# Rescheduling of the weight splits, convolution taps and attention steps from the second block's input projection through its output projection

A Trainium2 kernel in raw Bass, reviewed for correctness before it was run.

## The reference

~~~python
import jax, jax.numpy as jnp
from jax import lax
import numpy as np
import math
D_MODEL = 1024
BATCH = 1
SEQ = 256
DEPTH = 1
PLE_DIM = 256
CONV_WIDTH = D_MODEL // 2
CONV_HEADS = 8
CONV_K = 3
SGU_WIDTH = D_MODEL // 2
SGU_HEADS = 8
SGU_HEAD_DIM = SGU_WIDTH // SGU_HEADS
CHUNK = 128
MIX_WIDTH = CONV_WIDTH + SGU_WIDTH
IN_PROJ_WIDTH = 3 * CONV_WIDTH + 2 * SGU_WIDTH
N_GROUPS = 4
EXPERTS_PER_GROUP = 8
TOP_K_INNER = 2
D_EXPERT = D_MODEL // 2
EPS = 1e-6
def rmsnorm(x, g):
    xf = x.astype(jnp.float32)
    y = xf * lax.rsqrt(jnp.mean(xf * xf, axis=-1, keepdims=True) + EPS)
    return (y * g.astype(jnp.float32)).astype(x.dtype)
def layernorm(x, g):
    xf = x.astype(jnp.float32)
    mu = jnp.mean(xf, axis=-1, keepdims=True)
    xc = xf - mu
    y = xc * lax.rsqrt(jnp.mean(xc * xc, axis=-1, keepdims=True) + EPS)
    return (y * g.astype(jnp.float32)).astype(x.dtype)
def short_conv_mixer(b_gate, c_gate, x_in, w_conv):
    seq = x_in.shape[1]
    z = c_gate * x_in
    zp = jnp.pad(z, ((0, 0), (CONV_K - 1, 0), (0, 0)))
    conv = sum(zp[:, k:k + seq, :] * w_conv[k] for k in range(CONV_K))
    return b_gate * conv
def sgu_mixer(u, v, g_sgu, w_spatial, b_spatial):
    bsz, seq, _ = v.shape
    v = layernorm(v, g_sgu)
    vc = v.reshape(bsz, seq // CHUNK, CHUNK, SGU_HEADS, SGU_HEAD_DIM)
    causal = jnp.tril(jnp.ones((CHUNK, CHUNK), dtype=bool))
    ws = jnp.where(causal[None], w_spatial, jnp.zeros_like(w_spatial))
    mixed = jnp.einsum('hts,bcshd->bcthd', ws, vc) + b_spatial.T[None, None, :, :, None]
    return u * mixed.reshape(bsz, seq, SGU_WIDTH)
def hierarchical_moe(h, w_group, b_group, w_router, b_router, w_gate, w_up, w_down):
    bsz, seq, d = h.shape
    t = h.reshape(bsz * seq, d)
    g_logits = (t @ w_group).astype(jnp.float32) + b_group.astype(jnp.float32)
    g_prob = jax.nn.softmax(g_logits, axis=-1)
    g_w, g_idx = lax.top_k(g_prob, 1)
    e_logits = jnp.einsum('td,gde->tge', t, w_router).astype(jnp.float32) + b_router.astype(jnp.float32)
    e_sel = jnp.take_along_axis(e_logits, g_idx[:, :, None], axis=1)[:, 0]
    e_val, e_idx = lax.top_k(e_sel, TOP_K_INNER)
    e_w = jax.nn.softmax(e_val, axis=-1) * g_w
    inner = jnp.sum(jax.nn.one_hot(e_idx, EXPERTS_PER_GROUP, dtype=jnp.float32) * e_w[..., None], axis=1)
    comb = (jax.nn.one_hot(g_idx[:, 0], N_GROUPS, dtype=jnp.float32)[:, :, None]
            * inner[:, None, :]).astype(h.dtype)
    y = jnp.zeros_like(t)
    for g in range(N_GROUPS):
        a = jnp.einsum('td,edf->tef', t, w_gate[g])
        b = jnp.einsum('td,edf->tef', t, w_up[g])
        hid = jax.nn.silu(a) * b * comb[:, g, :, None]
        y = y + jnp.einsum('tef,efd->td', hid, w_down[g])
    return y.reshape(bsz, seq, d)
def first_inputs(seed: int = 0) -> dict:
    key = jax.random.key(seed)
    ks = jax.random.split(key, 24)
    f32 = jnp.float32
    n = lambda k, shape, scale: jax.random.normal(k, shape, f32) * scale
    gain = lambda k, shape: 1.0 + 0.05 * jax.random.normal(k, shape, f32)
    L, G, E = DEPTH, N_GROUPS, EXPERTS_PER_GROUP
    return {
        "x": n(ks[0], (BATCH, SEQ, D_MODEL), 1.0),
        "p": n(ks[1], (DEPTH, BATCH, SEQ, PLE_DIM), 1.0),
        "g_mix": gain(ks[2], (L, D_MODEL)),
        "w_in": n(ks[3], (L, D_MODEL, IN_PROJ_WIDTH), D_MODEL ** -0.5),
        "w_conv": n(ks[4], (L, CONV_K, CONV_WIDTH), CONV_K ** -0.5),
        "g_sgu": gain(ks[5], (L, SGU_WIDTH)),
        "w_spatial": n(ks[6], (L, SGU_HEADS, CHUNK, CHUNK), CHUNK ** -0.5),
        "b_spatial": 1.0 + n(ks[7], (L, SGU_HEADS, CHUNK), 0.1),
        "w_out": n(ks[8], (L, MIX_WIDTH, D_MODEL), MIX_WIDTH ** -0.5),
        "g_ffn": gain(ks[9], (L, D_MODEL)),
        "w_group": n(ks[10], (L, D_MODEL, G), D_MODEL ** -0.5),
        "b_group": n(ks[11], (L, G), 0.01),
        "w_router": n(ks[12], (L, G, D_MODEL, E), D_MODEL ** -0.5),
        "b_router": n(ks[13], (L, G, E), 0.01),
        "w_gate": n(ks[14], (L, G, E, D_MODEL, D_EXPERT), D_MODEL ** -0.5),
        "w_up": n(ks[15], (L, G, E, D_MODEL, D_EXPERT), D_MODEL ** -0.5),
        "w_down": n(ks[16], (L, G, E, D_EXPERT, D_MODEL), D_EXPERT ** -0.5),
        "g_ple": gain(ks[17], (L, D_MODEL)),
        "w_ple_gate": n(ks[18], (L, D_MODEL, D_MODEL), D_MODEL ** -0.5),
        "w_ple_proj": n(ks[19], (L, PLE_DIM, D_MODEL), PLE_DIM ** -0.5),
        "g_final": gain(ks[20], (D_MODEL,)),
    }
def first_block(x, p, g_mix, w_in, w_conv, g_sgu, w_spatial, b_spatial, w_out, g_ffn,
              w_group, b_group, w_router, b_router, w_gate, w_up, w_down,
              g_ple, w_ple_gate, w_ple_proj, g_final):
    splits = [CONV_WIDTH, 2 * CONV_WIDTH, 3 * CONV_WIDTH, 3 * CONV_WIDTH + SGU_WIDTH]
    for i in range(DEPTH):
        h = rmsnorm(x, g_mix[i])
        z = h @ w_in[i]
        b_gate, c_gate, x_in, u, v = jnp.split(z, splits, axis=-1)
        y_conv = short_conv_mixer(b_gate, c_gate, x_in, w_conv[i])
        y_sgu = sgu_mixer(jax.nn.gelu(u), jax.nn.gelu(v), g_sgu[i],
                          w_spatial[i], b_spatial[i])
        x = x + jnp.concatenate([y_conv, y_sgu], axis=-1) @ w_out[i]
        x = x + hierarchical_moe(rmsnorm(x, g_ffn[i]), w_group[i], b_group[i], w_router[i],
                                 b_router[i], w_gate[i], w_up[i], w_down[i])
        gate = jax.nn.sigmoid(rmsnorm(x, g_ple[i]) @ w_ple_gate[i])
        x = x + gate * (p[i] @ w_ple_proj[i])
    return rmsnorm(x, g_final)
CHUNK_2 = 64
CONV_DIM = D_MODEL // 2
CONV_WIDTH_2 = 31
N_HEADS = 8
HEAD_DIM = 64
ATT_DIM = N_HEADS * HEAD_DIM
QBLOCK = 128
D_FF = ((8 * D_MODEL + 3 * 256 - 1) // (3 * 256)) * 256
IN_COLS = 2 * CONV_DIM + 3 * ATT_DIM + 2 * D_MODEL
def rmsnorm_2(x, g):
    xf = x.astype(jnp.float32)
    y = xf * lax.rsqrt(jnp.mean(xf * xf, axis=-1, keepdims=True) + EPS)
    return (y * g.astype(jnp.float32)).astype(x.dtype)
def layernorm_2(x, g, b):
    xf = x.astype(jnp.float32)
    mu = jnp.mean(xf, axis=-1, keepdims=True)
    var = jnp.mean(jnp.square(xf - mu), axis=-1, keepdims=True)
    y = (xf - mu) * lax.rsqrt(var + EPS)
    return (y * g.astype(jnp.float32) + b.astype(jnp.float32)).astype(x.dtype)
def causal_depthwise_conv(u, w, b):
    k, c = w.shape
    up = jnp.pad(u, ((0, 0), (k - 1, 0), (0, 0)))
    y = lax.conv_general_dilated(
        up, w[:, None, :].astype(u.dtype), window_strides=(1,), padding='VALID',
        dimension_numbers=('NWC', 'WIO', 'NWC'), feature_group_count=c)
    return y + b.astype(u.dtype)
def stick_breaking_attention(q, k, v):
    s_len = q.shape[1]
    scale = 1.0 / math.sqrt(q.shape[-1])
    outs = []
    for i in range(s_len // QBLOCK):
        q0 = i * QBLOCK
        q1 = q0 + QBLOCK
        qb = q[:, q0:q1].astype(jnp.float32)
        kb = k[:, :q1].astype(jnp.float32)
        vb = v[:, :q1].astype(jnp.float32)
        z = jnp.einsum('bqhd,bkhd->bhqk', qb, kb) * scale
        t_idx = q0 + jnp.arange(QBLOCK)[:, None]
        s_idx = jnp.arange(q1)[None, :]
        mask = s_idx < t_idx
        log_1m = jnp.where(mask, jax.nn.log_sigmoid(-z), 0.0)
        rev_excl = lax.cumsum(log_1m, axis=3, reverse=True) - log_1m
        a = jnp.where(mask, jnp.exp(jax.nn.log_sigmoid(z) + rev_excl), 0.0)
        outs.append(jnp.einsum('bhqk,bkhd->bqhd', a, vb))
    return jnp.concatenate(outs, axis=1).astype(q.dtype)
def second_inputs(seed: int = 0) -> dict:
    key = jax.random.key(seed)
    ks = jax.random.split(key, 20)
    f32 = jnp.float32
    def w(k, shape, fan_in):
        return jax.random.normal(k, shape, f32) * (fan_in ** -0.5)
    def gain(k, n):
        return 1.0 + 0.05 * jax.random.normal(k, (n,), f32)
    def bias(k, n):
        return 0.02 * jax.random.normal(k, (n,), f32)
    return {
        'x': jax.random.normal(ks[0], (BATCH, SEQ, D_MODEL), f32),
        'norm_mix_pre': gain(ks[1], D_MODEL),
        'w_in': w(ks[2], (D_MODEL, IN_COLS), D_MODEL),
        'conv_dw_w': w(ks[3], (CONV_WIDTH_2, CONV_DIM), CONV_WIDTH_2),
        'conv_dw_b': bias(ks[4], CONV_DIM),
        'conv_ln_g': gain(ks[5], CONV_DIM),
        'conv_ln_b': bias(ks[6], CONV_DIM),
        'w_conv_branch': w(ks[7], (CONV_DIM, D_MODEL), CONV_DIM),
        'b_conv_branch': bias(ks[8], D_MODEL),
        'w_att_branch': w(ks[9], (ATT_DIM, D_MODEL), ATT_DIM),
        'w_out': w(ks[10], (D_MODEL, D_MODEL), D_MODEL),
        'norm_mix_post': gain(ks[11], D_MODEL),
        'norm_ffn_pre': gain(ks[12], D_MODEL),
        'w_ffn_up': w(ks[13], (D_MODEL, 2 * D_FF), D_MODEL),
        'w_ffn_down': w(ks[14], (D_FF, D_MODEL), D_FF),
        'norm_ffn_post': gain(ks[15], D_MODEL),
    }
def second_block(x, norm_mix_pre, w_in, conv_dw_w, conv_dw_b, conv_ln_g, conv_ln_b,
              w_conv_branch, b_conv_branch, w_att_branch, w_out, norm_mix_post,
              norm_ffn_pre, w_ffn_up, w_ffn_down, norm_ffn_post):
    b, s, d = x.shape
    for _ in range(DEPTH):
        h = rmsnorm_2(x, norm_mix_pre)
        proj = jnp.einsum('bsd,de->bse', h, w_in)
        splits = np.cumsum([2 * CONV_DIM, ATT_DIM, ATT_DIM, ATT_DIM, D_MODEL]).tolist()
        conv_in, q, k, v, g_conv, g_att = jnp.split(proj, splits, axis=-1)
        u = jax.nn.glu(conv_in, axis=-1)
        u = causal_depthwise_conv(u, conv_dw_w, conv_dw_b)
        u = jax.nn.silu(layernorm_2(u, conv_ln_g, conv_ln_b))
        conv_out = jnp.einsum('bsc,cd->bsd', u, w_conv_branch) + b_conv_branch
        q = q.reshape(b, s, N_HEADS, HEAD_DIM)
        k = k.reshape(b, s, N_HEADS, HEAD_DIM)
        v = v.reshape(b, s, N_HEADS, HEAD_DIM)
        att = stick_breaking_attention(q, k, v).reshape(b, s, ATT_DIM)
        att_out = jnp.einsum('bsc,cd->bsd', att, w_att_branch)
        merged = jax.nn.sigmoid(g_conv) * conv_out + jax.nn.sigmoid(g_att) * att_out
        mix = jnp.einsum('bsd,de->bse', merged, w_out)
        x = x + rmsnorm_2(mix, norm_mix_post)
        h = rmsnorm_2(x, norm_ffn_pre)
        gu = jnp.einsum('bsd,df->bsf', h, w_ffn_up)
        gate, up = jnp.split(gu, 2, axis=-1)
        ff = jnp.einsum('bsf,fd->bsd', jax.nn.silu(gate) * up, w_ffn_down)
        x = x + rmsnorm_2(ff, norm_ffn_post)
    return x
def setup_inputs(seed=0):
    out = dict(first_inputs(seed))
    for name, value in second_inputs(seed + 1).items():
        if name != "x":
            out[name + "_2"] = value
    return out
def reference(
    x, p, g_mix, w_in, w_conv, g_sgu, w_spatial, b_spatial, w_out, g_ffn, w_group, b_group,
    w_router, b_router, w_gate, w_up, w_down, g_ple, w_ple_gate, w_ple_proj, g_final,
    norm_mix_pre_2, w_in_2, conv_dw_w_2, conv_dw_b_2, conv_ln_g_2, conv_ln_b_2, w_conv_branch_2,
    b_conv_branch_2, w_att_branch_2, w_out_2, norm_mix_post_2, norm_ffn_pre_2, w_ffn_up_2,
    w_ffn_down_2, norm_ffn_post_2,
):
    x = first_block(
        x, p, g_mix, w_in, w_conv, g_sgu, w_spatial, b_spatial, w_out, g_ffn, w_group, b_group,
        w_router, b_router, w_gate, w_up, w_down, g_ple, w_ple_gate, w_ple_proj, g_final,
    )
    return second_block(
        x, norm_mix_pre_2, w_in_2, conv_dw_w_2, conv_dw_b_2, conv_ln_g_2, conv_ln_b_2,
        w_conv_branch_2, b_conv_branch_2, w_att_branch_2, w_out_2, norm_mix_post_2,
        norm_ffn_pre_2, w_ffn_up_2, w_ffn_down_2, norm_ffn_post_2,
    )
_drawn_inputs = setup_inputs
def setup_inputs(seed=0):
    import zlib
    import numpy as np
    out = dict(_drawn_inputs(seed))
    spreads = {}
    factors = {'b_group': 2.791,
     'b_router': 3.754,
     'g_ple': 6.17,
     'conv_ln_b_2': 5.093,
     'b_conv_branch_2': 2.992}
    for name, (base, spread) in spreads.items():
        noise = np.random.default_rng([zlib.crc32(name.encode()), seed]).standard_normal(out[name].shape)
        drawn = base * np.exp(spread * noise) if base else spread * noise
        out[name] = __import__('jax').numpy.asarray(drawn.astype(out[name].dtype))
    for name, factor in factors.items():
        out[name] = (out[name] * factor).astype(out[name].dtype)
    return out
~~~

## The kernel before

This version passed the check below.

Parts that the change does not touch are left out, as marked.

~~~python
from contextlib import ExitStack
import numpy as np
import concourse.bass as bass
from concourse import mybir
F32 = mybir.dt.float32
R32 = mybir.dt.float32r
I32 = mybir.dt.int32
ALU = mybir.AluOpType
ACT = mybir.ActivationFunctionType
AX = mybir.AxisListType.X
M, ADD, SUB, MAX = ALU.mult, ALU.add, ALU.subtract, ALU.max
T = 256
D = 1024
NE = 32
CAP = 64
NP = NE // 2
NQ = NE // 4
ASK = NP // 2
EPS = 1e-6
RING = 8
N0 = 7
N1 = N0 + 96
SLOTS = ([0, 1, 2, 3, 8, 0, 1], [2, 3, 8, 0, 9, 1, 5, 7, 4, 6], [2, 3, 0, 1])
SLOT = 4096
C_ID, C_U, C_TRI, C_NM, C_NONE, C_IOTA, C_IX, C_SLOT = 0, 128, 256, 384, 512, 640, 704, 712
N_CST = 713
VEC = {}
# ... lines 28 to 33 left out
N_VEC = _at
def moe_order():
    return [(k, 2 * q + r) for q in range(NP) for k in "gud" for r in range(2)]
def stream():
    out = [("in1", i) for i in range(5)] + [("out1", i) for i in range(2)]
    out += moe_order()
    out += [("pgate", i) for i in range(2)] + [("in2", i) for i in range(9)]
    out += [("ab", 0), ("cb", 0)] + [("out2", i) for i in range(2)]
    out += [("fup", i) for i in range(11)] + [("fdn", i) for i in range(6)]
    return out
# ... lines 44 to 69 left out
def build(nc, dr, out_ap):
    ctx = ExitStack()
    with ctx:
        def sem(name):
            return ctx.enter_context(nc.semaphore(name))
        def sig(name, keys):
            return Sig(sem(name), keys)
        ring = ctx.enter_context(nc.sbuf_tensor("ring", [128, RING, SLOT], F32))
        ring_at = nc.sbuf_base - 4 * RING * SLOT
        cst = ctx.enter_context(nc.sbuf_tensor("cst", [128, N_CST], F32))
        vec = ctx.enter_context(nc.sbuf_tensor("vec", [128, N_VEC], F32))
        wr = ctx.enter_context(nc.sbuf_tensor("wr", [128, 8, 36], F32))
        SCT = nc.alloc_sbuf_tensor_at("sct", [128, 256], R32, offset=nc.sbuf_base - 4 * 8 * 36)
        ones = ctx.enter_context(nc.sbuf_tensor("ones", [128, 3, 128], F32))
        flag = ctx.enter_context(nc.sbuf_tensor("flag", [128, 1], I32))
        gsq = ctx.enter_context(nc.sbuf_tensor("gsq", [128, 8], F32))
        gpre = ctx.enter_context(nc.sbuf_tensor("gpre", [128, 8], F32))
        eps = ctx.enter_context(nc.sbuf_tensor("eps", [128, 2], F32))
        NAR = 22528
        arena = ctx.enter_context(nc.sbuf_tensor("arena", [128, NAR], F32))
        arena_at = nc.sbuf_base - 4 * NAR
        ps = [ctx.enter_context(nc.psum_tensor(f"ps{i}", [128, 512], F32)) for i in range(8)]
# ... lines 92 to 105 left out
        U = cst[:, C_U:C_U + 128]
# ... lines 107 to 131 left out
        WH = nc.alloc_sbuf_tensor_at("wh", [128, 8, 1024], R32, offset=ring_at + 16 * SLOT)
        WL = nc.alloc_sbuf_tensor_at("wl", [128, 8, 1024], R32, offset=ring_at + 24 * SLOT)
        pieces = [(key, j) for key in order if key[0] not in ("g", "u", "d") for j in range(2 if key == ("fdn", 5) else 4)]
        n_piece = {k: i for i, k in enumerate(pieces)}
        FIRST = n_piece[("pgate", 0), 0]
        P = ([("in1", 0, j) for j in range(4)] + [("in1", 1, i) for i in range(2)]
# ... lines 138 to 142 left out
             + [("ab", 0, j) for j in range(8)] + [("cb", 0, j) for j in range(8)]
             + [("out2", n, j) for n in range(2) for j in range(4)]
             + [("fup", n, j) for n in range(11) for j in range(4)]
             + [("fdn", k, x) for k in range(16) for x in range(2)]
# ... lines 147 to 191 left out
        split_to = {"act": 0, "dve": 0}
        def split_hi(e, n):
            for i in range(split_to["act"], min(n, len(pieces))):
                (name, m), j = pieces[i]
                if i == 1:
# ... lines 197 to 208 left out
                e.activation(wh(i), raw_piece(i), ACT.Copy).then_inc(*hi.up(i))
            split_to["act"] = max(split_to["act"], min(n, len(pieces)))
        def split_lo(e, n):
            for i in range(split_to["dve"], min(n, len(pieces))):
                e.wait_ge(*hi.at(i))
                e.tensor_tensor(wl(i), raw_piece(i), wh(i), SUB).then_inc(*lo.up(i))
            split_to["dve"] = max(split_to["dve"], min(n, len(pieces)))
        def mm(e, o, l, r, first, final):
            return e.matmul(o, l, r, start=first, stop=final, skip_group_check=True)
        def three(e, out, name, n, j, xh, xl, ready=None, cn=8, sub=None, between=None):
# ... lines 219 to 231 left out
            k.then_inc(*proj.up(name, n, j if sub is None else 2 * j + sub))
        def four(e, outs, name, n, xh, xl, ready, first=None, at=None, rounded_rows=None):
            i0 = n_piece[(name, n), 0]
            for j in range(4):
# ... lines 236 to 249 left out
            for c in range(8):
# ... lines 251 to 264 left out
                if first is None and at is not None:
                    at(e, c)
        def four_late(e, outs, name, n, xh, xl, ready, at):
            i0 = n_piece[(name, n), 0]
            for j in range(4):
# ... lines 270 to 276 left out
            for j in range(4):
# ... lines 278 to 280 left out
                k.then_inc(*proj.up(name, n, j))
        def wide(e, out, name, n, i, xh, xl, ready=None, halves=(range(8),)):
            i0 = n_piece[(name, n), 0]
            sl = slice(i * 128, i * 128 + 128)
# ... lines 285 to 318 left out
        XT = A(0, 8, 256)
        XK = A(2048, 2, 1024)
        SQ0 = A(6144, 8, 256)
        WS = A(8192, 8, 256)
        PP = A(4096, 8, 256)
        o = 12288
        VG = A(o, 2, 512)
        UG = A(o + 1024, 4, 256)
        Z = A(o + 2048, 4, 258)
        CR = A(o + 3080, 4, 256)
        BB = A(o + 4104, 4, 128)
        PT = A(o + 4864, 2, 256)
        PPW = A(o + 2560, 2, 1024)
        SM = A(o + 5384, 720)
        R2B = A(9216, 256)
        R1B = A(9472, 256)
        XGH, XGL = rounded("in_h", 10240, 8, 256), rounded("in_l", 0, 8, 256)
        MIXH, MIXL = rounded("mix_h", 6144, 8, 256), rounded("mix_l", 4096, 8, 256)
        LB = SM[:, 0:36]
# ... lines 338 to 380 left out
        CB = [0, 1, 2, 7]
        def mixer_pe(e):
# ... lines 383 to 393 left out
            for i in range(2):
                wide(e, ps[i][:, :], "in1", 1, i, XGH, XGL)
            for j in range(4):
                b = CB[j]
# ... lines 398 to 422 left out
        def out1_pe(e):
            def part(n, i):
                e.wait_ge(*bgate.at(2 * n + i))
                wide(e, ps[CB[2 * n + i]][:, :], "out1", n, i, MIXH, MIXL, mix, ((0, 1, 4, 5), (6, 7, 2, 3)))
            def turn(n):
                e.wait_ge(*x1.at(n, 1))
# ... lines 429 to 579 left out
        def mixer_act(e):
            e.preload_act_table_set("sqrt_and_others")
            e.wait_ge(l_vec, 16)
            for c in range(8):
# ... lines 584 to 586 left out
                if c in (4, 6):
                    e.activation(SQ0[:, c, :], XT[:, c, :], ACT.Square).then_inc(*sq0_a.up(c))
            split_hi(e, 4)
            e.wait_ge(*made.at("eps"))
            e.wait_ge(*means.at("r1"))
            root(e, "r1", R1B, ps[2][:, 0:256])
            split_hi(e, 8)
            e.wait_ge(l_xk, 16)
            for i in range(2):
# ... lines 596 to 601 left out
            for j in range(4):
                e.wait_ge(*u_.at(j))
                e.activation(UG[:, j, :], UG[:, j, :], ACT.Gelu_apprx_tanh).then_inc(*gelu_u.up(j))
            split_hi(e, 12)
            e.wait_ge(*recips.at("rt"))
            for i in range(2):
                e.wait_ge(*proj.at("in1", 1, i))
                e.activation(VG[:, i, :], ps[i][:, :], ACT.Gelu_apprx_tanh, scale=RT[:, i:i + 1],
                             accum_out=VS[:, i:i + 1]).then_inc(*gelu_v.up(i))
            split_hi(e, 16)
            for i in range(2):
                e.wait_ge(*xc.at(i))
# ... lines 614 to 617 left out
            root(e, "vv", VV, VV)
            split_hi(e, 24)
            for c in (0, 1, 4, 5, 6, 7, 2, 3):
                if c < 4:
                    e.wait_ge(*bgate.at(c))
                    e.activation(MIXH[:, c, :], CR[:, c, :], ACT.Copy).then_inc(*mix_h.up(c))
                else:
                    e.wait_ge(*mixed.at(c - 4))
                    e.activation(MIXH[:, c, :], Z[:, c - 4, 2:258], ACT.Copy).then_inc(*mix_h.up(c))
                split_hi(e, {0: 25, 1: 26, 2: 27}.get(c, 0))
        def out1_act(e):
            def copied(q):
# ... lines 630 to 632 left out
            def squares(n, i):
# ... lines 634 to 636 left out
                e.activation(SM[:, 188:700], XK[:, i, n * 512:n * 512 + 512],
                             ACT.Square, scale=1.0 / 32, accum_out=R2P[:, n, i:i + 1]).then_inc(*s2.up(n, i))
            split_hi(e, FIRST)
            copied(1)
            squares(0, 0)
# ... lines 642 to 663 left out
        LG = two(36)
        GL, EL = LG[:, :, 0:4], LG[:, :, 4:36].rearrange("p i (g e) -> p i g e", g=4)
# ... lines 666 to 681 left out
        RW = small(4).rearrange("p (k n) -> p k n", k=2)
        GW = small(128).rearrange("p (i e n) -> p i e n", i=2, e=NE)
# ... lines 684 to 692 left out
        PB = (7, 5, 6, 0)
# ... lines 694 to 726 left out
        def route_dve(e):
            def first_max(src, n, mx, eq, mn):
# ... lines 729 to 734 left out
                e.wait_ge(*vc.at())
                e.tensor_reduce(mn, eq, AX, ALU.min).then_inc(*vc.up())
                e.wait_ge(*vc.at())
                e.tensor_tensor(eq, i8, mn.unsqueeze(2).to_broadcast([128, 2, n]), ALU.is_equal).then_inc(*vc.up())
# ... lines 739 to 807 left out
        SB = rounded("sb", m, 2, 256)
        SBF = SB[:, :, :].bitcast(F32).rearrange("p i (e s) -> p i e s", e=4)
        HD = A(m + 512, 512)
        HT = A(m + 1024, 4, 128)
        YH, YL = rounded("y_h", m + 1536, 512), rounded("y_l", m + 2048, 512)
        YH2, YL2 = rounded("y_h2", 2048, 512), rounded("y_l2", 2560, 512)
        POT = A(m + 2560, 256)
        HC = A(6144, 8, 4 * CAP)
# ... lines 816 to 1071 left out
        def moe_act(e):
            for q in range(NP):
# ... lines 1074 to 1086 left out
                if q == NP - 1:
                    split_hi(e, FIRST + 1)
                for n in range(2):
                    e.wait_ge(*dn.at(q, n))
# ... lines 1091 to 1095 left out
        OV = [slot("d", 2 * ASK - 2 + r) for r in range(2)]
        HO = OV[0][:, 0:2048].rearrange("p (c n) -> p c n", c=8)
        WG = [OV[0][:, 2048 + 1024 * k:3072 + 1024 * k].rearrange("p (c n) -> p c n", c=8) for k in range(2)]
        OH = OV[1][:, 0:1024].rearrange("p (c n) -> p c n", c=4)
        WD = OV[1][:, 1024:1536].rearrange("p (c n) -> p c n", c=4)
        OS, COT = OV[1][:, 1536:1792], OV[1][:, 1792:2048]
        X1F = OV[1][:, 2048:4096].rearrange("p (c n) -> p c n", c=2)
        CO = em.rearrange("p i g e -> p i (g e)")
# ... lines 1104 to 1211 left out
        XPH, XPL = rounded("ple_h", o + 2560, 8, 256), rounded("ple_l", o + 4608, 8, 256)
        H5H, H5L = rounded("h5_h", 4096, 8, 256), rounded("h5_l", 6144, 8, 256)
        SQ = A(10240, 8, 256)
        RB = A(o + 512, 4, 256)
        TM = A(o + 1536, 4, 256)
# ... lines 1217 to 1221 left out
        scaled = sig("scaled", range(8))
        sum3 = sig("sum3", ["four", "two", "all"])
        sum4 = sig("sum4", ["four", "two", "all"])
        SUM4 = RB[:, 1, :]
        gate = sig("gate", range(8))
# ... lines 1227 to 1236 left out
        def added(e, out, ready, steps):
            e.wait_ge(*ready.at(7))
            e.tensor_tensor(SQ[:, 0:4, :], SQ[:, 0:4, :], SQ[:, 4:8, :], ADD).then_inc(*steps.up("four"))
            e.wait_ge(*steps.at("four"))
            e.tensor_tensor(SQ[:, 0:2, :], SQ[:, 0:2, :], SQ[:, 2:4, :], ADD).then_inc(*steps.up("two"))
            e.wait_ge(*steps.at("two"))
            e.tensor_tensor(out, SQ[:, 0, :], SQ[:, 1, :], ADD).then_inc(*steps.up("all"))
        def ple_pe(e):
            four(e, [ps[j][:, 0:256] for j in range(4)], "pgate", 0, XPH, XPL, ple, first=ple_h)
            e.wait_ge(*sum3.at("all"))
            mm(e, ps[7][:, 0:256], inv1024, SQ[:, 0, :], True, True).then_inc(*means.up("r3"))
# ... lines 1248 to 1251 left out
        def ple_act(e):
            split_hi(e, FIRST + 4)
        def ple_act_rows(e):
            for c in range(8):
# ... lines 1256 to 1258 left out
            for c in range(8):
                e.activation(SQ[:, c, :], XT[:, c, :], ACT.Square).then_inc(*sq3.up(c))
            split_hi(e, FIRST + 5)
            def parts(j):
                e.wait_ge(*x3.at(j))
                if j == 0:
                    e.wait_ge(*made.at("gpre"))
                e.activation(H5H[:, j, :], XT[:, j, :], ACT.Copy, scale=gpre[:, j:j + 1]).then_inc(*h5_h.up(j))
                e.wait_ge(*sq3.at(j))
                e.activation(SQ[:, j, :], XT[:, j, :], ACT.Square).then_inc(*sq4.up(j))
# ... lines 1269 to 1271 left out
            for j in range(8):
                if j == 1:
                    e.wait_ge(*means.at("r3"))
                    root(e, "r3", RB[:, 0, :], ps[7][:, 0:256])
                    e.preload_act_table_set("sigmoid_and_others")
                split_hi(e, FIRST + 8 + min(j, 4))
                if j >= 1:
                    sigmoid(j - 1)
# ... lines 1280 to 1284 left out
            parts(7)
            split_hi(e, FIRST + 16)
        def ple_dve(e):
            split_lo(e, FIRST + 4)
# ... lines 1289 to 1305 left out
            def parts(j):
                e.wait_ge(*x3.at(j))
                e.wait_ge(*h5_h.at(j))
                e.scalar_tensor_tensor(out=H5L[:, j, :], in0=XT[:, j, :], scalar=gpre[:, j:j + 1], in1=H5H[:, j, :],
                                       op0=M, op1=SUB).then_inc(*h5.up(j))
            for j in range(8):
# ... lines 1312 to 1314 left out
                else:
                    scale(j - 1)
                split_lo(e, FIRST + min(6 + j, 8))
                if j >= 2:
                    add(j - 2)
# ... lines 1320 to 1328 left out
        SGC = A(2048, 8, 256)
        SGA = A(o + 512, 8, 256)
        CU = A(10240, 4, 286)
        CA = A(8192, 4, 256)
        QT = A(8192 + 1024, 4, 256)
        KT = A(o + 2560, 4, 256)
        VT = A(o + 3584, 2, 512)
        AB = [A(at, 384) for at in (o + 4608, o + 4992, 11384, 11768)]
        ATH, ATL = rounded("at_h", o + 5376, 4, 256), rounded("at_l", o + 6400, 4, 256)
        assert 11384 + 768 <= o
        GS = KT
        TP = A(19712, 4, 256)
        IDR, NMR = rounded("id_r", 20736, 128), rounded("nm_r", 20864, 128)
        IN2 = n_piece[("in2", 0), 0]
        gs_in = sig("gs_in", range(4))
        r4m = sig("r4m", [0])
# ... lines 1345 to 1373 left out
        def dw(j, k):
            return vec[:, VEC["dw_w"] + 4 * k + j:VEC["dw_w"] + 4 * k + j + 1]
        def taps_dve(e, n):
            for j, k in todo["dve"][:n]:
                src = CU[:, j, k:k + 256]
# ... lines 1379 to 1445 left out
        def softplus_dve(e, h):
            e.wait_ge(*s_ln.at(h))
            e.scalar_tensor_tensor(out=AB[h % 4], in0=ps[2 + h % 4][:, 0:384], scalar=0.0, in1=AB[h % 4], op0=MAX,
                                   op1=ADD).then_inc(*s_sp.up(h))
        def weights_act(e, h):
            e.wait_ge(*s_suf.at(h))
            e.activation(AB[h % 4], ps[2 + h % 4][:, 0:384], ACT.Exp).then_inc(*s_at.up(h))
        def in2_pe(e):
            def norms(e, c):
                if c == 5:
                    e.wait_ge(*scaled.at(7))
                    for x in range(5):
                        sum_gained(e, x)
                if c >= 5:
                    sum_gained(e, c)
            e.wait_ge(*scaled.at(3))
            four_late(e, [ps[j][:, 0:256] for j in range(4)], "in2", 0, H5H, H5L, h5, norms)
            for j in range(4):
                e.wait_ge(*(scaled.at(4 + j) if j < 3 else roots.at("r45")))
                three(e, ps[4 + j][:, 0:256], "in2", 1, j, H5H, H5L)
            e.wait_ge(*gs_in.at(3))
            e.wait_ge(*sum4.at("all"))
            mm(e, ps[3][:, 0:256], inv1024, SUM4, True, True).then_inc(*means.up("r4"))
            for j in range(4):
                e.wait_ge(*(gs_in.at(j) if j < 3 else r4m.at(0)))
                three(e, ps[j][:, 0:256], "in2", 2, j, H5H, H5L)
            for j in range(4):
                e.wait_ge(*glu.at(j))
                three(e, ps[4 + j][:, 0:256], "in2", 3, j, H5H, H5L)
                if j == 1:
                    scores(e, 0)
            for i in range(2):
                k = e.transpose(ps[4][:, i * 128:i * 128 + 128], R45[:, i * 128:i * 128 + 128], ident)
            k.then_inc(*rcol.up("turned"))
            suffix(e, 0)
            wide(e, ps[0][:, :], "in2", 4, 0, H5H, H5L)
            suffix(e, 1)
            scores(e, 1)
            wide(e, ps[1][:, :], "in2", 4, 1, H5H, H5L)
        def in2_act(e):
            e.wait_ge(*means.at("r5"))
            root(e, "r45", R45, ps[7][:, 0:256], squared=1)
            e.preload_act_table_set("sigmoid_and_others")
            split_hi(e, IN2 + 12)
            for j in range(4):
                e.wait_ge(*gs_in.at(j))
                e.activation(GS[:, j, :], GS[:, j, :], ACT.Sigmoid).then_inc(*gs_sig.up(j))
            e.preload_act_table_set("natural_log_exp_and_others")
            split_hi(e, IN2 + 14)
            for x, (dst, at) in enumerate(((IDR[:, :], C_ID), (NMR[:, :], C_NM))):
                if x == 0:
                    for was in emptied(*last_in(8)):
                        e.wait_ge(*was)
                e.activation(dst, cst[:, at:at + 128], ACT.Copy).then_inc(*masks.up(x))
            e.wait_ge(*means.at("r4"))
            e.activation(R4, ps[3][:, 0:256], ACT.Copy).then_inc(*r4m.up(0))
            for j in range(8):
                split_hi(e, IN2 + 15 + j)
                if j == 0:
                    e.wait_ge(*tap_v.at(3, 0))
                taps_act(e, 1)
                if j == 6:
                    softplus_act(e, 0)
            softplus_act(e, 1)
            split_hi(e, IN2 + 23)
            weights_act(e, 0)
            split_hi(e, IN2 + 24)
            taps_act(e, 3)
            e.wait_ge(*rc.at(0))
            for i in range(2):
                e.wait_ge(*proj.at("in2", 4, i))
                e.activation(VT[:, i, :], ps[i][:, :], ACT.Copy, scale=RC[:, i:i + 1]).then_inc(*vv.up(i))
                if i == 0:
                    weights_act(e, 1)
                    softplus_act(e, 2)
                    taps_act(e, 3)
            softplus_act(e, 3)
        def in2_dve(e):
            recip(e, "r45", R45)
            e.wait_ge(*recips.at("r45"))
            for j in range(4):
                e.wait_ge(*proj.at("in2", 0, j))
                e.tensor_tensor(GS[:, j, :], ps[j][:, 0:256], R45, M).then_inc(*gs_in.up(j))
            split_lo(e, IN2 + 8)
            added(e, SUM4, sq4, sum4)
            split_lo(e, IN2 + 10)
            for j in range(4):
                e.wait_ge(*gs_sig.at(j))
                e.tensor_tensor(GS[:, j, :], GS[:, j, :], R45, M).then_inc(*gs_.up(j))
            e.wait_ge(*sum4.at("all"))
            e.memset(CU[:, :, 0:30], 0.0).then_inc(*cpad.up(0))
            for j in range(4):
                e.wait_ge(*proj.at("in2", 1, j))
                e.wait_ge(*gs_.at(j))
                e.tensor_tensor(CU[:, j, 30:286], ps[4 + j][:, 0:256], GS[:, j, :], M).then_inc(*glu.up(j))
                split_lo(e, IN2 + 4 + j + 7)
            e.wait_ge(*glu.at(3))
            e.wait_ge(*cpad.at(0))
            e.tensor_scalar(CA[:, 3, :], CU[:, 3, 0:256], dw(3, 0), vcol("dw_b", 3), M, ADD).then_inc(*tap_v.up(3, 0))
            for j in range(4):
                e.wait_ge(*proj.at("in2", 2, j))
                e.scalar_tensor_tensor(out=QT[:, j, :], in0=ps[j][:, 0:256], scalar=0.125, in1=R45, op0=M,
                                       op1=M).then_inc(*q_.up(j))
                split_lo(e, IN2 + 8 + j + 7)
                taps_dve(e, 3)
            for j in range(4):
                if j == 3:
                    softplus_dve(e, 0)
                e.wait_ge(*proj.at("in2", 3, j))
                e.tensor_tensor(KT[:, j, :], ps[4 + j][:, 0:256], R45, M).then_inc(*k_.up(j))
                split_lo(e, IN2 + 12 + j + 7)
                if j < 3:
                    taps_dve(e, 3)
            e.wait_ge(*rcol.at("turned"))
            e.tensor_copy(RC, ps[4][:, 0:256].rearrange("p (i n) -> p i n", i=2)[:, :, 0]).then_inc(*rc.up(0))
            taps_dve(e, 3)
            softplus_dve(e, 1)
            taps_dve(e, 3)
            split_lo(e, IN2 + 24)
            taps_dve(e, 12)
            softplus_dve(e, 2)
            taps_dve(e, 6)
        def att_pe(e):
            for g in range(16):
                n, j = chunks[g]
                if g % 2 == 0:
                    e.wait_ge(*(vv.at(g // 2) if g < 4 else sg_in.at(g // 2 - 2)))
                three(e, ps[g // 2 % 2][:, g % 2 * 256:g % 2 * 256 + 256], "in2", 5 + n, j, H5H, H5L)
                if g in (1, 5):
                    scores(e, 2 + g // 4)
                if g in (0, 2, 4, 6, 8, 10):
                    suffix(e, 2 + g // 2)
                if g in (1, 4, 8, 12):
                    values(e, (1, 4, 8, 12).index(g))
        def att_dve(e):
            def gate(z):
                n, j = chunks[2 * z + 1]
                dst, jj = (SGC if n < 2 else SGA), 4 * (n % 2) + j - 1
                e.wait_ge(*proj.at("in2", 5 + n, j))
                e.tensor_tensor(dst[:, jj:jj + 2, :], ps[z % 2][:, :].rearrange("p (a b) -> p a b", a=2),
                                R45.unsqueeze(1).to_broadcast([128, 2, 256]), M).then_inc(*sg_in.up(z))
            def rest(j):
                e.wait_ge(*at_h.at(j))
                e.tensor_tensor(ATL[:, j, :], ps[6 + j % 2][:, 0:256], ATH[:, j, :], SUB).then_inc(*at_l.up(j))
            for g in range(16):
                if g and g % 2 == 0:
                    gate(g // 2 - 1)
                split_lo(e, IN2 + 20 + min(g, 14) + 7)
                if g in (3, 6, 10, 14):
                    rest((3, 6, 10, 14).index(g))
                if g == 0:
                    softplus_dve(e, 3)
                taps_dve(e, 3)
                if g in (2, 4, 6, 8):
                    softplus_dve(e, 3 + g // 2)
            taps_dve(e, 1000)
            e.wait_ge(*tap_p.at(30))
            for j in range(3):
                e.wait_ge(*tap_v.at(j, 30))
            e.tensor_tensor(TP[:, 0:2, :], CA[:, 0:2, :], CA[:, 2:4, :], ADD).then_inc(*sum_mu.up("two"))
            e.wait_ge(*sum_mu.at("two"))
            e.tensor_tensor(TP[:, 0, :], TP[:, 0, :], TP[:, 1, :], ADD).then_inc(*sum_mu.up("all"))
            gate(7)
        def att_act(e):
            def rounded_part(j):
                e.wait_ge(*s_val.at(2 * j + 1))
                e.activation(ATH[:, j, :], ps[6 + j % 2][:, 0:256], ACT.Copy).then_inc(*at_h.up(j))
            for g in range(16):
                if g in (1, 3, 5, 7, 9, 11):
                    weights_act(e, 2 + g // 2)
                if g in (2, 4, 6, 8):
                    softplus_act(e, 3 + g // 2)
                if g in (2, 5, 9, 13):
                    rounded_part((2, 5, 9, 13).index(g))
                if g == 12:
                    e.preload_act_table_set("sigmoid_and_others")
                split_hi(e, IN2 + 20 + g + 7)
                taps_act(e, 1)
                if g in (12, 14, 15):
                    sigmoids(e, (0, None, 4, 5)[g - 12])
            taps_act(e, 1000)
        def att_pool(e):
# ... lines 1628 to 1631 left out
        TMP = A(6144, 4, 256)
        RS = A(6144 + 1280, 256)
        CAH, CAL = rounded("ca_h", 4096, 4, 256), rounded("ca_l", 5120, 4, 256)
        MGH, MGL = rounded("mg_h", 8192, 8, 256), rounded("mg_l", 10240, 8, 256)
        AB0, CB0 = n_piece[("ab", 0), 0], n_piece[("cb", 0), 0]
        ca_c = sig("ca_c", range(4))
        ca_sq = sq4.then(range(4))
# ... lines 1639 to 1648 left out
        mg_h = ca_h.then(range(8))
        mg_l = ca_l.then(range(8))
        CBK, CBW = (0, 1, 5, 6, 4, 7, 2, 3), (None, None, 3, 4, 2, 5, 6, 7)
        def merge_pe(e):
# ... lines 1653 to 1677 left out
        def merge_act(e):
# ... lines 1679 to 1688 left out
            e.preload_act_table_set("silu_and_others")
            split_hi(e, AB0 + 7)
            for x in range(5):
                if x < 4:
                    e.wait_ge(*ca_n.at(x))
                    e.activation(CA[:, x, :], CA[:, x, :], ACT.Silu, scale=vcol("ln_g", x),
                                 bias=vcol("ln_b", x)).then_inc(*ca_s.up(x))
                if x:
                    e.wait_ge(*ca_s.at(x - 1))
                    e.activation(CAH[:, x - 1, :], CA[:, x - 1, :], ACT.Copy).then_inc(*ca_h.up(x - 1))
            split_hi(e, AB0 + 8)
            e.preload_act_table_set("sqrt_and_others")
            split_hi(e, OUT2 + 4)
            for j in range(8):
                e.wait_ge(*mg.at(j))
                if j == 0:
                    e.wait_ge(*ca_l.at(3))
                e.activation(MGH[:, j, :], SGC[:, j, :], ACT.Copy).then_inc(*mg_h.up(j))
        def merge_dve(e):
            def gated(j):
                e.wait_ge(*sg.at(4 + j // 2))
                e.wait_ge(*proj.at("ab", 0, j))
                e.tensor_tensor(SGA[:, j, :], SGA[:, j, :], ps[2 + j % 6][:, 0:256], M).then_inc(*ma.up(j))
            e.wait_ge(*means.at("mu"))
            for x in range(4):
                e.tensor_tensor(CA[:, x, :], CA[:, x, :], ps[0][:, 0:256], SUB).then_inc(*ca_c.up(x))
            gated(0)
            e.wait_ge(*ca_sq.at(3))
            e.tensor_tensor(TMP[:, 0:2, :], TMP[:, 0:2, :], TMP[:, 2:4, :], ADD).then_inc(*sum_var.up("two"))
            e.wait_ge(*sum_var.at("two"))
            e.tensor_tensor(TMP[:, 0, :], TMP[:, 0, :], TMP[:, 1, :], ADD).then_inc(*sum_var.up("all"))
            gated(1)
            recip(e, "rs", RS)
            e.wait_ge(*recips.at("rs"))
            for x in range(4):
                e.wait_ge(*ca_c.at(x))
                e.tensor_tensor(CA[:, x, :], CA[:, x, :], RS, M).then_inc(*ca_n.up(x))
            for j in range(2, 5):
                gated(j)
            for x in range(4):
                e.wait_ge(*ca_h.at(x))
                e.tensor_tensor(CAL[:, x, :], CA[:, x, :], CAH[:, x, :], SUB).then_inc(*ca_l.up(x))
            split_lo(e, AB0 + 7)
            for j in range(5, 8):
                gated(j)
            split_lo(e, OUT2 + 4)
            e.wait_ge(*sg.at(0))
            for j in range(8):
                e.wait_ge(*proj.at("cb", 0, j))
                e.scalar_tensor_tensor(out=SGC[:, j, :], in0=ps[CBK[j]][:, 0:256], scalar=vcol("b_cb", j),
                                       in1=SGC[:, j, :], op0=ADD, op1=M).then_inc(*mc.up(j))
                e.wait_ge(*mc.at(j))
                e.wait_ge(*ma.at(j))
                e.tensor_tensor(SGC[:, j, :], SGC[:, j, :], SGA[:, j, :], ADD).then_inc(*mg.up(j))
                if j:
                    e.wait_ge(*mg_h.at(j - 1))
                    e.tensor_tensor(MGL[:, j - 1, :], SGC[:, j - 1, :], MGH[:, j - 1, :], SUB).then_inc(*mg_l.up(j - 1))
            e.wait_ge(*mg_h.at(7))
            e.tensor_tensor(MGL[:, 7, :], SGC[:, 7, :], MGH[:, 7, :], SUB).then_inc(*mg_l.up(7))
        MX = A(2048, 8, 256)
        SQM = A(4096, 8, 256)
        R6 = A(6144 + 1280, 256)
        ES = A(6144, 256)
        XUH, XUL = rounded("up_h", 19712, 8, 256), rounded("up_l", 14336, 8, 256)
        OUT2 = n_piece[("out2", 0), 0]
        MB = (0, 1, 5, 6, 7, 2, 3, 0)
        sq6 = ca_sq.then(range(8))
        sum6 = sig("sum6", ["four", "six", "pair", "all"])
        sum7 = sig("sum7", ["eps", "four", "two", "one", "all"])
        mx = sig("mx", range(8))
        x4s = sig("x4s", range(8))
        s6 = sig("s6", ["turned", "column"])
        x5 = sig("x5", range(8))
        up_h = mg_h.then(range(8))
        up = mg_l.then(range(8))
        sq7 = sq6.then(range(8))
        def out2_pe(e):
            e.wait_ge(*mc.at(3))
            four(e, [ps[MB[j]][:, 0:256] for j in range(4)], "out2", 0, MGH, MGL, mg_l)
            for j in range(4, 8):
                e.wait_ge(*(mx.at(0) if j == 7 else mc.at(j + 1)))
                three(e, ps[MB[j]][:, 0:256], "out2", 1, j - 4, MGH, MGL)
            e.wait_ge(*sum6.at("all"))
            mm(e, ps[4][:, 0:256], inv1024, SQM[:, 0, :], True, False)
            e.wait_ge(*sq6.at(7))
            mm(e, ps[4][:, 0:256], inv1024, SQM[:, 7, :], False, True).then_inc(*means.up("r6"))
            e.wait_ge(*mx.at(4))
            for x in range(12):
                mm(e, ps[7][:, 0:256], MGH[:, 0, 0:128], MGH[:, 0, :], x == 0, x == 11)
        def out2_act(e):
            split_hi(e, OUT2 + 8)
            for jj in range(8):
                n, j = jj // 4, jj % 4
                e.wait_ge(*proj.at("out2", n, j))
                if jj == 0:
                    e.wait_ge(*mg_l.at(7))
                e.activation(SQM[:, jj, :], ps[MB[jj]][:, 0:256], ACT.Square).then_inc(*sq6.up(jj))
                e.activation(MX[:, jj, :], ps[MB[jj]][:, 0:256], ACT.Copy, scale=vcol("post2", jj)).then_inc(*mx.up(jj))
                split_hi(e, OUT2 + (8, 8, 8, 12, 12, 13, 14, 14)[jj])
            e.wait_ge(*means.at("r6"))
            root(e, "r6", R6, ps[4][:, 0:256])
            for j in range(8):
                e.wait_ge(*x5.at(j))
                e.activation(XUH[:, j, :], XT[:, j, :], ACT.Copy, scale=vcol("fpre2", j)).then_inc(*up_h.up(j))
                e.activation(SQM[:, j, :], XT[:, j, :], ACT.Square).then_inc(*sq7.up(j))
            split_hi(e, OUT2 + 16)
        def out2_dve(e):
            split_lo(e, OUT2 + 6)
            recip(e, "r4", R4)
            e.wait_ge(*recips.at("r4"))
            for c in range(8):
                if c == 4:
                    split_lo(e, OUT2 + 8)
                e.scalar_tensor_tensor(out=XT[:, c, :], in0=XT[:, c, :], scalar=vcol("g_final", c), in1=R4, op0=M,
                                       op1=M).then_inc(*x4.up(c))
            split_lo(e, OUT2 + 12)
            e.wait_ge(*sq6.at(3))
            e.tensor_tensor(SQM[:, 0:2, :], SQM[:, 0:2, :], SQM[:, 2:4, :], ADD).then_inc(*sum6.up("four"))
            e.wait_ge(*sq6.at(5))
            e.wait_ge(*sum6.at("four"))
            e.tensor_tensor(SQM[:, 0:2, :], SQM[:, 0:2, :], SQM[:, 4:6, :], ADD).then_inc(*sum6.up("six"))
            e.wait_ge(*sum6.at("six"))
# ... lines 1811 to 1813 left out
            e.tensor_tensor(SQM[:, 0, :], SQM[:, 0, :], SQM[:, 6, :], ADD).then_inc(*sum6.up("all"))
            split_lo(e, OUT2 + 14)
            e.wait_ge(*roots.at("r6"))
            for j in range(9):
# ... lines 1818 to 1828 left out
            e.wait_ge(*sq7.at(7))
            e.tensor_tensor(SQM[:, 0:4, :], SQM[:, 0:4, :], SQM[:, 4:8, :], ADD).then_inc(*sum7.up("four"))
            e.wait_ge(*sum7.at("four"))
            e.tensor_tensor(SQM[:, 0:2, :], SQM[:, 0:2, :], SQM[:, 2:4, :], ADD).then_inc(*sum7.up("two"))
            e.wait_ge(*sum7.at("two"))
            e.tensor_tensor(SQM[:, 0, :], SQM[:, 0, :], SQM[:, 1, :], ADD).then_inc(*sum7.up("one"))
            e.wait_ge(*sum7.at("one"))
            e.tensor_tensor(SQM[:, 0, :], SQM[:, 0, :], ES, ADD).then_inc(*sum7.up("all"))
            split_lo(e, OUT2 + 16)
        FFH = rounded("ff_h", 8192, 22, 256)
        FFL = [rounded("ff_l0", 16384, 13, 256), rounded("ff_l1", 0, 8, 256), rounded("ff_l2", 14080, 1, 256)]
        def ffl(k):
            return FFL[0][:, k, :] if k < 13 else FFL[1][:, k - 13, :] if k < 21 else FFL[2][:, 0, :]
        TG = A(2048, 4, 256)
        GB = A(3072, 1024)
# ... lines 1844 to 1846 left out
        OUT = A(6144, 2, 1024)
        SCR = A(19712, 2, 1024)
# ... lines 1849 to 1866 left out
        def emptied_bank(e, use):
# ... lines 1868 to 1872 left out
            else:
                e.wait_ge(*mx.at(max(j for j in range(8) if MB[j] == bank[use])))
        def up_pe(e):
            for use in uses[:4]:
                emptied_bank(e, use)
            four(e, [ps[bank[use]][:, 0:256] for use in uses[:4]], "fup", 0, XUH, XUL, up, rounded_rows=up_h)
            for jj in range(2, 22):
                s, j = jj // 2, jj % 2
# ... lines 1881 to 1899 left out
        def up_act(e):
            e.dma_start(GB, dr["gpost"].partition_broadcast(128)).then_inc(l_gb, 16)
            for jj in range(22):
# ... lines 1903 to 1910 left out
                e.activation(FFH[:, jj, :], TG[:, 2 + jj % 2, :], ACT.Copy).then_inc(*ff_h.up(jj))
                split_hi(e, n_piece[("fup", s), 2 * j + 1] + 7)
                if jj == 9:
                    for i in range(2):
# ... lines 1915 to 1984 left out
        def down_act(e):
            for k in range(22):
                split_hi(e, n_piece[("fdn", k // 4), k % 4] + 7)
            e.preload_act_table_set("sqrt_and_others")
            e.wait_ge(*proj.at("fup", 10, 3))
# ... lines 1990 to 2020 left out
        src_of = {"in1": "w_in", "out1": "w_out", "pgate": "w_pg", "in2": "w_in2", "cb": "w_cb",
                  "ab": "w_ab", "out2": "w_out2", "fup": "w_up2", "fdn": "w_dn2"}
        def loads(e):
            e.dma_start(XT[:, 0:4, :], dr["xT"][:, 0:4, :]).then_inc(l_xT, 16)
# ... lines 2025 to 2194 left out
def kernel(**inputs):
# ... lines 2196 to 2199 left out
    for name, a in _layout({k: np.asarray(v) for k, v in inputs.items()}).items():
        a = np.ascontiguousarray(a)
        arrays["in_" + name] = a
        dr[name] = nc.dram_tensor("in_" + name, a.shape, mybir.dt.from_np(a.dtype), kind="ExternalInput").ap()
    out = nc.dram_tensor("out_0", (1, T, D), F32, kind="ExternalOutput").ap()
# ... lines 2205 to 2208 left out
~~~

## The change

The change rebalances the engines across the second block's attention and merge phases. The first half of the value projection is issued ahead of the suffix sums, so that PE does not idle on the softplus chain, and the head-0 exponentials move behind the first value eviction. On the Vector engine the low-part weight splits run less far ahead: convolution taps take the freed time, and the remaining splits go into gaps of the merge phase. The first half of the output projection switches to `four_late`, which should let it start with less of its weight split ready.

~~~diff
--- before.py
+++ after.py
@@ -1476,10 +1476,10 @@
                     scores(e, 0)
             for i in range(2):
                 k = e.transpose(ps[4][:, i * 128:i * 128 + 128], R45[:, i * 128:i * 128 + 128], ident)
             k.then_inc(*rcol.up("turned"))
+            wide(e, ps[0][:, :], "in2", 4, 0, H5H, H5L)
             suffix(e, 0)
-            wide(e, ps[0][:, :], "in2", 4, 0, H5H, H5L)
             suffix(e, 1)
             scores(e, 1)
             wide(e, ps[1][:, :], "in2", 4, 1, H5H, H5L)
         def in2_act(e):
@@ -1506,17 +1506,16 @@
                 taps_act(e, 1)
                 if j == 6:
                     softplus_act(e, 0)
             softplus_act(e, 1)
-            split_hi(e, IN2 + 23)
-            weights_act(e, 0)
             split_hi(e, IN2 + 24)
             taps_act(e, 3)
             e.wait_ge(*rc.at(0))
             for i in range(2):
                 e.wait_ge(*proj.at("in2", 4, i))
                 e.activation(VT[:, i, :], ps[i][:, :], ACT.Copy, scale=RC[:, i:i + 1]).then_inc(*vv.up(i))
                 if i == 0:
+                    weights_act(e, 0)
                     weights_act(e, 1)
                     softplus_act(e, 2)
                     taps_act(e, 3)
             softplus_act(e, 3)
@@ -1589,14 +1588,14 @@
                 e.tensor_tensor(ATL[:, j, :], ps[6 + j % 2][:, 0:256], ATH[:, j, :], SUB).then_inc(*at_l.up(j))
             for g in range(16):
                 if g and g % 2 == 0:
                     gate(g // 2 - 1)
-                split_lo(e, IN2 + 20 + min(g, 14) + 7)
+                split_lo(e, IN2 + 20 + min(g, 14) + 7 - g // 4)
                 if g in (3, 6, 10, 14):
                     rest((3, 6, 10, 14).index(g))
                 if g == 0:
                     softplus_dve(e, 3)
-                taps_dve(e, 3)
+                taps_dve(e, 6 if g in (4, 8, 12) else 3)
                 if g in (2, 4, 6, 8):
                     softplus_dve(e, 3 + g // 2)
             taps_dve(e, 1000)
             e.wait_ge(*tap_p.at(30))
@@ -1717,22 +1716,23 @@
             e.tensor_tensor(TMP[:, 0:2, :], TMP[:, 0:2, :], TMP[:, 2:4, :], ADD).then_inc(*sum_var.up("two"))
             e.wait_ge(*sum_var.at("two"))
             e.tensor_tensor(TMP[:, 0, :], TMP[:, 0, :], TMP[:, 1, :], ADD).then_inc(*sum_var.up("all"))
             gated(1)
+            split_lo(e, AB0 + 3)
             recip(e, "rs", RS)
             e.wait_ge(*recips.at("rs"))
             for x in range(4):
                 e.wait_ge(*ca_c.at(x))
                 e.tensor_tensor(CA[:, x, :], CA[:, x, :], RS, M).then_inc(*ca_n.up(x))
+            split_lo(e, AB0 + 4)
             for j in range(2, 5):
                 gated(j)
             for x in range(4):
                 e.wait_ge(*ca_h.at(x))
                 e.tensor_tensor(CAL[:, x, :], CA[:, x, :], CAH[:, x, :], SUB).then_inc(*ca_l.up(x))
             split_lo(e, AB0 + 7)
             for j in range(5, 8):
                 gated(j)
-            split_lo(e, OUT2 + 4)
             e.wait_ge(*sg.at(0))
             for j in range(8):
                 e.wait_ge(*proj.at("cb", 0, j))
                 e.scalar_tensor_tensor(out=SGC[:, j, :], in0=ps[CBK[j]][:, 0:256], scalar=vcol("b_cb", j),
@@ -1763,9 +1763,9 @@
         up = mg_l.then(range(8))
         sq7 = sq6.then(range(8))
         def out2_pe(e):
             e.wait_ge(*mc.at(3))
-            four(e, [ps[MB[j]][:, 0:256] for j in range(4)], "out2", 0, MGH, MGL, mg_l)
+            four_late(e, [ps[MB[j]][:, 0:256] for j in range(4)], "out2", 0, MGH, MGL, mg_l, lambda e, c: None)
             for j in range(4, 8):
                 e.wait_ge(*(mx.at(0) if j == 7 else mc.at(j + 1)))
                 three(e, ps[MB[j]][:, 0:256], "out2", 1, j - 4, MGH, MGL)
             e.wait_ge(*sum6.at("all"))
~~~

## The check

The check is the build for the chip, then a run in the instruction-level simulator with its race detector on. The run must end, and the outputs must be finite and agree with the reference within bounds. The ways it can end:

A. it passes
B. a data race: two accesses to the same memory (SBUF, PSUM or DRAM) that nothing orders, a PSUM bank conflict among them
C. a semaphore race: a wait that different increments can meet, or an increment or clear that is not ordered with a wait and can change what the wait sees
D. deadlock or hang: instructions wait on each other for ever, whether the build finds the cycle, the simulator stops, or the run times out
E. NaN or inf turns up in an output or on the way
F. wrong values: finite, but they differ from the reference by more than the check allows
G. a read of memory that was never written or still holds another tile's data, or an access out of bounds
H. the build refuses the kernel: no space, an operand or instruction that the hardware rules do not allow, or a check of the builder such as low-precision accumulation
I. the chip stops the program with an error

## The review, before the run

**PSUM bank 0, moved `wide(e, ps[0][:, :], "in2", 4, 0, ...)`.** The previous reader of bank 0 is the DVE `QT` pass for j=0. The old order put `suffix(e, 0)` in between, which waits on a DVE step after all `q_`. In the new order `scores(e, 0)`, at j == 1, is still earlier on PE. It needs `QT` and `KT` of index 0, and `k_.at(0)` comes after every `q_` on DVE. So the bank is free, as the Trainium skill's "PSUM — Partial Sum Buffer" page requires of two engines sharing one.

**Pieces for that `wide`.** It needs low parts IN2+16..19. The `KT` loop at j=1 calls `split_lo(e, IN2 + 20)`, and that iteration depends only on earlier PE work. Safe.

**Bank 4.** The transposes write it, DVE copies it to `RC`, and `scores(e, 1)` overwrites it. `suffix(e, 1)` still sits between and needs `softplus_dve(e, 1)`, which follows the copy. Safe.

**`weights_act(e, 0)` later on ACT.** It waits on `s_suf.at(0)`, which PE reaches after `wide(…,0)` with no need of ACT beyond `softplus_act(0)`. The order 0, 1 of the `s_at` increments is kept. Dropping `split_hi(IN2 + 23)` is harmless, because `split_hi(IN2 + 24)` follows. Safe.

**Attention splits.** The new bound is IN2+27+min(g,14)−g//4, which is 27..30, 30..33, 33..36, 36, 37, 38, 38. PE at chunk g needs about IN2+20+g, so the loop always leads. It ends at IN2+38. `in2` has 9×4 = 36 pieces, so that is AB0+2; before the change it ended at AB0+5.

**Merge, `ab` pieces.** The `ab` and `cb` keys each yield four pieces, so `ab` is AB0..AB0+3, `cb` is AB0+4..AB0+7, and OUT2 = AB0+8. `gated(0)` and `gated(1)` need only AB0. `split_lo(AB0 + 3)` precedes `recip(e, "rs", RS)`, and `split_lo(AB0 + 4)` follows the normalisation. This holds if PE does not issue `ab` outputs 6 and 7 before the variance matmul. `merge_pe` is not shown, so this point stays open.

**Merge, `cb` pieces: the place that deserves the least trust.** `split_lo(e, AB0 + 7)` uses an exclusive bound, from `range(split_to["dve"], min(n, len(pieces)))`. It therefore splits AB0+4, AB0+5 and AB0+6 and leaves AB0+7.

The old code picked up AB0+7 through `split_lo(e, OUT2 + 4)`, placed just before the `cb` loop. That call also covered the last `cb` piece, not only `out2` pieces, and the change removes it. The next DVE split is `split_lo(e, OUT2 + 6)` at the top of `out2_dve`, after all of `merge_dve`.

The `cb` loop waits for all eight outputs: `e.wait_ge(*proj.at("cb", 0, j))`. `three` signals output `2 * j + sub`, so outputs 6 and 7 come from piece 3 of `cb`, which is AB0+7. Its product with the low weight part must wait for `lo` of that piece, and only DVE's `split_lo` raises `lo`.

The loop should finish j = 0..5. At j = 6 DVE waits for PE, PE waits for `lo` of AB0+7, and DVE issues that only after the loop. ACT then stops at `mg.at(6)`. No other shown path splits the piece, and `split_to` has only the "act" and "dve" counters.

**`four_late` in `out2_pe`.** The callback shape `(e, c)` matches `norms(e, c)`. `mg_l` follows `mg_h` on DVE, so waiting on `mg_l` covers both operands. Safe, if it is reached.

**Ring loads.** Post-MoE items reuse four slots. `out2` item 0 needs the `in2` 7 pieces (IN2+28..31) split, which DVE does by g = 6. Safe.

**Numerics, dtypes, shapes.** The arithmetic is unchanged apart from product order in one projection. No new buffers or reads of unwritten memory.

A 2%, B 2%, C 1%, D 92%, E 0.5%, F 1%, G 1%, H 0.3%, I 0.2%

Forecast: D

## The result

The version deadlocked.

~~~text
DeadlockException: Deadlock detected!
simulate(): machine quiescent with 16 timeline(s) still parked — deadlock:
  core 0 I-13237: parked on SemWait { wait: SyncWait { sync_type: semaphore, id: 113, ant_name: Some("proj"), wait_mode: sem_ge_imm, wait_value: Some(79), wait_reg: None }, receive_overhead_ns: 7 }
  core 0 I-13239: parked on DeviceAcquire { device: Engine { engine: DVE, component: WAIT_STAGE }, role: OTHER, parts: DeviceParts { mask: 65535, mode: 0 } }
  core 0 I-15936: parked on SemWait { wait: SyncWait { sync_type: semaphore, id: 239, ant_name: Some("mg"), wait_mode: sem_ge_imm, wait_value: Some(7), wait_reg: None }, receive_overhead_ns: 8 }
  core 0 I-15938: parked on DeviceAcquire { device: Engine { engine: Activation, component: WAIT_STAGE }, role: OTHER, parts: DeviceParts { mask: 65535, mode: 0 } }
  core 0 I-15940: parked on DeviceAcquire { device: Engine { engine: Activation, component: WAIT_STAGE }, role: OTHER, parts: DeviceParts { mask: 65535, mode: 0 } }
  core 0 I-16660: parked on SemWait { wait: SyncWait { sync_type: semaphore, id: 115, ant_name: Some("lo"), wait_mode: sem_ge_imm, wait_value: Some(80), wait_reg: None }, receive_overhead_ns: 0 }
  core 0 I-16705: parked on SemWait { wait: SyncWait { sync_type: semaphore, id: 96, ant_name: Some("barrier_Pool_Activation_PE_DVE_SP_gather"), wait_mode: sem_ge_imm, wait_value: Some(4), wait_reg: None }, receive_overhead_ns: 8 }
  core 0 I-8347: parked on DeviceAcquire { device: Engine { engine: PE, component: WAIT_STAGE }, role: OTHER, parts: DeviceParts { mask: 65535, mode: 0 } }
  core 0 I-8347: parked on SemWait { wait: SyncWait { sync_type: semaphore, id: 115, ant_name: Some("lo"), wait_mode: sem_ge_imm, wait_value: Some(80), wait_reg: None }, receive_overhead_ns: 29 }
  core 0 I-8348: parked on DeviceAcquire { device: Engine { engine: PE, component: WAIT_STAGE }, role: OTHER, parts: DeviceParts { mask: 65535, mode: 0 } }
  core 0 I-8349: parked on DeviceAcquire { device: Engine { engine: PE, component: WAIT_STAGE }, role: OTHER, parts: DeviceParts { mask: 65535, mode: 0 } }
  core 0 I-8350: parked on DeviceAcquire { device: Engine { engine: PE, component: WAIT_STAGE }, role: OTHER, parts: DeviceParts { mask: 65535, mode: 0 } }
  core 0 I-8352: parked on DeviceAcquire { device: Engine { engine: PE, component: WAIT_STAGE }, role: OTHER, parts: DeviceParts { mask: 65535, mode: 0 } }
  Core 0: PE waits for DVE, DVE waits for PE.
  The program has branches, so an instruction said to be still to come may never run.
[cut]
~~~

## The repair

A later version passed the same check. Against the failing version:

~~~diff
--- before.py
+++ after.py
@@ -1726,18 +1726,19 @@
             split_lo(e, AB0 + 4)
             for j in range(2, 5):
                 gated(j)
             for x in range(4):
                 e.wait_ge(*ca_h.at(x))
                 e.tensor_tensor(CAL[:, x, :], CA[:, x, :], CAH[:, x, :], SUB).then_inc(*ca_l.up(x))
             split_lo(e, AB0 + 7)
             for j in range(5, 8):
                 gated(j)
+            split_lo(e, AB0 + 8)
             e.wait_ge(*sg.at(0))
             for j in range(8):
                 e.wait_ge(*proj.at("cb", 0, j))
                 e.scalar_tensor_tensor(out=SGC[:, j, :], in0=ps[CBK[j]][:, 0:256], scalar=vcol("b_cb", j),
                                        in1=SGC[:, j, :], op0=ADD, op1=M).then_inc(*mc.up(j))
                 e.wait_ge(*mc.at(j))
                 e.wait_ge(*ma.at(j))
                 e.tensor_tensor(SGC[:, j, :], SGC[:, j, :], SGA[:, j, :], ADD).then_inc(*mg.up(j))
                 if j:
~~~

## Why

**The fault.** The change deletes `split_lo(e, OUT2 + 4)` from `merge_dve`, just before the `cb` loop. The name suggests that it prepares `out2` pieces, but it was also the only call that split the last `cb` piece on the Vector engine in time.

`split_lo` runs over `range(split_to["dve"], min(n, len(pieces)))`, so its bound is exclusive. Each `ab` or `cb` entry gives four pieces. `ab` is therefore AB0..AB0+3, `cb` is AB0+4..AB0+7, and OUT2 = AB0+8. The remaining `split_lo(e, AB0 + 7)` stops after AB0+6 and leaves AB0+7 unsplit.

**The numbers, if `order` follows `stream()`.** The pieces before `ab` number 20 for `in1`, 8 for `out1`, 8 for `pgate` and 36 for `in2`. That makes AB0 = 72 and AB0+7 = 79. If `Sig` counts increments in key order, piece 79 is announced when `lo` reaches 80. The message shows PE parked on `lo` with wait value 80.

**Code order.**
- PE: the waiter on `lo` ≥ 80 is in the work for `cb` output 6, since output `2 * j + sub` with j = 3 gives outputs 6 and 7. Its `proj` increment comes after that wait.
- DVE: the loop's `e.wait_ge(*proj.at("cb", 0, j))` for j = 6 comes first. The next Vector split is `split_lo(e, OUT2 + 6)` at the top of `out2_dve`, after the loop.
- ACT: the loop in `merge_act` waits on `mg.at(j)`.

PE waits for a `lo` increment that DVE holds behind the loop, and DVE waits for a `proj` increment that PE holds behind the `lo` wait. The tool says the same: "PE waits for DVE, DVE waits for PE." ACT is a follower. Its `mg` wait for 7 is `mg.at(6)`, which DVE raises only after output 6.

The `proj` value 79 fits the same trip. With 72 outputs before `cb`, output 6 is the 79th. Part of the list `P` is left out, so 72 is inferred from the visible shapes.

**The repair.** `split_lo(e, AB0 + 8)` before the `cb` loop splits AB0+7, so `lo` reaches 80 before DVE first waits on `cb` outputs. Its own wait, `hi.at` for that piece, is met by `split_hi(e, AB0 + 8)` on ACT, which precedes ACT's `mg` waits, so no new cycle arises. This is the one added line, and it cures the cycle rather than hiding it: it restores the missing producer ahead of its consumer.

The repaired version passed with every other edit in place. The moved `wide` and `weights_act(e, 0)`, the smaller split bounds in `att_dve`, the larger tap counts, the two earlier `split_lo` calls in the merge phase and `four_late` in `out2_pe` are therefore not the cause. Restoring the full `split_lo(e, OUT2 + 4)` should also break the cycle, but that is not run.

**Not settled.** Most of `three` and the body of `merge_pe` are left out, so the exact matmul that holds the wait is inferred. A second instruction, I-16660, also waits for `lo` ≥ 80. It may be a weight load waiting for its ring slot to be emptied, but the message does not name its engine. The I-16705 barrier wait fits an engine that had already finished its own code, but the message does not name that engine either.

## On a chip

Yes: PE and DVE would wait on each other for ever, ACT would wait on DVE, and the run would end in a timeout. This rests on the order of waits and increments in the code, and on the Trainium skill's "Debugging Trainium Hangs" page, which lists an unsatisfiable set of semaphore waits as a cause of kernel hangs.

## The review in hindsight

The review was right, and it named the exact piece and cycle. The deciding step was to treat the bound as exclusive: "It therefore splits AB0+4, AB0+5 and AB0+6 and leaves AB0+7." It then asked which removed line used to cover that piece, and found that the deleted `split_lo(e, OUT2 + 4)` did so "not only `out2` pieces". Tracing forward to the next Vector split at `split_lo(e, OUT2 + 6)` showed it behind the loop.

It also predicted the trip, j = 6, and the ACT stop at `mg.at(6)`. The message bears out both: `mg` is waited at 7, and PE waits on `lo` at 80. The one point it left open, the order of `ab` outputs 6 and 7 against the variance matmul, played no part: the repair leaves those lines alone and passes. Its merge check has one gap. Outputs 4 and 5 of `ab` need AB0+2, which the new code splits only after the wait on `means.at("mu")`, so PE must not issue them before the mean matmul either. The repaired version's pass shows that this did no harm here.

## What to carry to other kernels

A call that works "up to n" covers everything not yet done below n, so deleting or lowering one can drop earlier items that its name does not mention. After such a change, list the items each remaining call covers with the bound's exact end, and check every consumer's last item against them. When one engine both produces something that a second engine needs and waits for a result that the second engine makes from it, confirm that the producing call comes before that wait in the first engine's code order.
